# A change to a kernel

A Trainium2 kernel in raw Bass for eight cores. Each change is traced through the code before it is run; then its result is given, and at the end why.

## The inputs

From the reference program:

~~~python
D_MODEL = 1024
BATCH = 8
SEQ = 4096
DEPTH = 1
DEC_BATCH = 8
DEC_SEQ = 64
CHUNK = 64
HEAD_DIM = 64
SSM_WIDTH = D_MODEL // 2
SSM_HEADS = SSM_WIDTH // HEAD_DIM
SSM_GROUPS = 2
D_STATE = 128
CONV_W = 4
CONV_DIM = SSM_WIDTH + 2 * SSM_GROUPS * D_STATE
ATTN_WIDTH = D_MODEL - SSM_WIDTH
ATTN_HEADS = ATTN_WIDTH // HEAD_DIM
KV_HEADS = 2
Q_PER_KV = ATTN_HEADS // KV_HEADS
WINDOW = 128
WIN_CHUNKS = WINDOW // CHUNK
D_FF = 256 * math.ceil(8 * D_MODEL / (3 * 256))
IN_COLS = SSM_WIDTH + CONV_DIM + SSM_HEADS + ATTN_WIDTH + 2 * KV_HEADS * HEAD_DIM
V_COL_START = IN_COLS - KV_HEADS * HEAD_DIM
LN_EPS = 1e-5
RMS_EPS = 1e-5
DEEPNORM_ALPHA = (2.0 * DEPTH) ** 0.25
DEEPNORM_BETA = (8.0 * DEPTH) ** -0.25
def setup_inputs(seed: int = 0) -> dict:
    key = jax.random.key(seed)
    ks = jax.random.split(key, 24)
    f32 = jnp.float32
    def nrm(k, shape, scale):
        return scale * jax.random.normal(k, shape, f32)
    x_prompt = nrm(ks[0], (BATCH, SEQ, D_MODEL), 1.0)
    x_sample = nrm(ks[1], (DEC_BATCH, DEC_SEQ, D_MODEL), 1.0)
    state_conv = nrm(ks[2], (DEPTH, DEC_BATCH, CONV_W - 1, CONV_DIM), 1.0)
    state_ssm = nrm(ks[3], (DEPTH, DEC_BATCH, SSM_HEADS, HEAD_DIM, D_STATE), 0.1)
    cache_k = nrm(ks[4], (DEPTH, DEC_BATCH, WINDOW, KV_HEADS, HEAD_DIM), 1.0)
    cache_v = nrm(ks[5], (DEPTH, DEC_BATCH, WINDOW, KV_HEADS, HEAD_DIM), 1.0)
    w_in = nrm(ks[6], (DEPTH, D_MODEL, IN_COLS), D_MODEL ** -0.5)
    w_in = w_in * jnp.where(jnp.arange(IN_COLS) >= V_COL_START, DEEPNORM_BETA, 1.0).astype(f32)
    conv_w = nrm(ks[7], (DEPTH, CONV_W, CONV_DIM), CONV_W ** -0.5)
    conv_b = nrm(ks[8], (DEPTH, CONV_DIM), 0.01)
    dt0 = jnp.exp(jax.random.uniform(ks[9], (DEPTH, SSM_HEADS), f32, math.log(1e-3), math.log(1e-1)))
    dt_bias = dt0 + jnp.log(-jnp.expm1(-dt0))
    a_log = jnp.log(jax.random.uniform(ks[10], (DEPTH, SSM_HEADS), f32, 1.0, 16.0))
    d_skip = 1.0 + nrm(ks[11], (DEPTH, SSM_HEADS), 0.1)
    ssm_norm_w = 1.0 + nrm(ks[12], (DEPTH, SSM_WIDTH), 0.02)
    attn_sinks = nrm(ks[13], (DEPTH, ATTN_HEADS), 0.5)
    w_out = nrm(ks[14], (DEPTH, D_MODEL, D_MODEL), DEEPNORM_BETA * D_MODEL ** -0.5)
    ln1_g = 1.0 + nrm(ks[15], (DEPTH, D_MODEL), 0.02)
    ln1_b = nrm(ks[16], (DEPTH, D_MODEL), 0.02)
    w_gate = nrm(ks[17], (DEPTH, D_MODEL, D_FF), D_MODEL ** -0.5)
    w_up = nrm(ks[18], (DEPTH, D_MODEL, D_FF), D_MODEL ** -0.5)
    w_down = nrm(ks[19], (DEPTH, D_FF, D_MODEL), DEEPNORM_BETA * D_FF ** -0.5)
    ln2_g = 1.0 + nrm(ks[20], (DEPTH, D_MODEL), 0.02)
    ln2_b = nrm(ks[21], (DEPTH, D_MODEL), 0.02)
    return {'x_prompt': x_prompt, 'x_sample': x_sample, 'state_conv': state_conv, 'state_ssm': state_ssm,
            'cache_k': cache_k, 'cache_v': cache_v, 'w_in': w_in, 'conv_w': conv_w, 'conv_b': conv_b,
            'dt_bias': dt_bias, 'a_log': a_log, 'd_skip': d_skip, 'ssm_norm_w': ssm_norm_w,
            'attn_sinks': attn_sinks, 'w_out': w_out, 'ln1_g': ln1_g, 'ln1_b': ln1_b, 'w_gate': w_gate,
            'w_up': w_up, 'w_down': w_down, 'ln2_g': ln2_g, 'ln2_b': ln2_b}
~~~

## The kernel

This version passes the check below. Parts that the changes do not touch are left out, as marked.

~~~python
import numpy as np
import ml_dtypes
from contextlib import ExitStack
import concourse.bass as bass
import concourse.mybir as mybir
from concourse.bass_utils import run_bass_kernel_spmd
F32 = mybir.dt.float32
BF16 = mybir.dt.bfloat16
F32R = mybir.dt.float32r
AF = mybir.ActivationFunctionType
ALU = mybir.AluOpType
ALPHA = 2.0 ** 0.25
LN_EPS = 1e-5
RMS_EPS = 1e-5
IDF, TRI, MST, ONE, CW, CBI, DTB, ALOG, SNK, TOKM, MHALF = 0, 128, 256, 384, 512, 544, 552, 560, 568, 576, 577
G1C, B1C, DSK, WN, L1G, L1B, L2G, L2B, NCF = 584, 592, 600, 608, 1120, 2144, 3168, 4192, 5216
IDB, BIAS, NCB = 0, 128, 2176
NPC, RING = 43, 6
P_Z, P_Q, P_KV, P_X, P_G, P_D = 0, 2, 4, 5, 9, 31
FIRST = (5, 6, 7, 8, 4, 2, 3, 0, 1)
def interleave(main, side, first=0):
    out, n, done = [], len(main) - first, 0
    for k, item in enumerate(main):
        out.append(item)
        if k >= first:
            due = len(side) * (k - first + 1) // n
            out += side[done:due]
            done = due
    return out + side[done:]
def build(NP=32):
    nc = bass.Bass("TRN2", target_bir_lowering=False)
    TALL = NP * 128
    NT = NP // 4 + 1
    LAST = NT - 1
    NB = [1] + [4] * (NP // 4)
    def g0(t):
        return 4 * t - 3 if t else 0
    def row0(t, b):
        return (4 * (t - 1) + b) * 128
    def din(name, shape, dt=F32):
        return nc.dram_tensor(name, shape, dt, kind="ExternalInput").ap()
    def dout(name, shape, dt=F32):
        return nc.dram_tensor(name, shape, dt, kind="ExternalOutput").ap()
# ... lines 44 to 64 left out
    wscr = nc.dram_tensor("wscr", [NPC, 128, 2048], BF16, kind="Internal").ap()
    wscr_v = [wscr[i].rearrange("p (k c) -> p k c", c=256) for i in range(NPC)]
    es = ExitStack()
    with es:
        def sb(name, shape, dt=F32):
            return es.enter_context(nc.sbuf_tensor("sb_" + name, shape, dt))
        def sem(name):
            return es.enter_context(nc.semaphore(name))
# ... lines 73 to 77 left out
        slots = [sb(f"slot{i}", [128, 8, 256], BF16) for i in range(RING)]
# ... lines 79 to 82 left out
        act_b = sb("act", [128, 22, 512], BF16)
        act_s = sb("act_s", [128, 22, 64], BF16)
# ... lines 85 to 89 left out
        def sample(*dims):
            n, o = int(np.prod(dims)), taken[0]
            taken[0] += n
            ap = free_b[:, o:o + n]
            return ap if len(dims) == 1 else ap.rearrange("p (a b) -> p a b", b=dims[1])
# ... lines 95 to 100 left out
        UPP = sb("up", [128, 8, 512], BF16)
        UQ = sb("uq", [128, 4, 512], BF16)
        UZ = sb("uz", [128, 4, 512], BF16)
# ... lines 104 to 106 left out
        MT = [pre_ld[:, 1024 + 512 * i:1536 + 512 * i].bitcast(BF16).rearrange("p (h l) -> p h l", h=8)
              for i in range(2)]
        L_t = sb("L", [128, 8, 128])
        L = L_t[:]
# ... lines 111 to 120 left out
        S = sb("S", [128, 512])
# ... lines 122 to 129 left out
        PT = [xT[:, 2 * i:2 * i + 2, :] for i in range(2)]
# ... lines 131 to 143 left out
        def ln_small(k):
            return {n_: sb(f"{k}_{n_}", [128, w]) for n_, w in (("st", 12), ("mv", 2), ("ve", 1), ("rstd", 1), ("nmr", 1))}
        ln1 = [ln_small(f"l1{i}") for i in range(5)]
        ln2 = [ln_small(f"l2{i}") for i in range(5)]
        def ix(t, b):
            return b if t else 4
        def nd(t):
            return 5 if t == 1 else 4
        def rows(t, b):
            return hb[t % 2][b] if t else hbS
        def cols(b):
            return slice(b * 128, (b + 1) * 128)
        def x_of(t, kc, b):
            return xT[:, kc, cols(b)] if t else xT_s[:, kc, :]
        def up_of(t, c, b):
            return UPP[:, c, cols(b)] if t else UPP_s[:, c, :]
        def pre_of(t):
            return Upre if t else Upre_s
        def decay_of(t):
            return decay if t else decay_s
        def MT_of(t, par):
            return MT[par] if t else MT_s
        def e_of(t, k, b):
            n8 = nd(t if t else 1) * 8
            o = k * n8 + 8 * ix(t, b)
            return edt[:, o:o + 8]
        banks = [es.enter_context(nc.psum_tensor(f"bank{2 * i}", [128, 1024], F32)) for i in range(4)]
        def bank(k):
            return banks[k // 2][:, k % 2 * 512:(k % 2 + 1) * 512]
        def pair(k):
            return banks[k // 2][:]
        def cfc(off, n):
            return cf[:, off:off + n]
# ... lines 177 to 180 left out
        evac = [sem(f"bank{i}_emptied") for i in range(8)]
        pe_xt, pe_z, pe_zh, pe_q, pe_k, pe_v, pe_kvo, pe_dt, pe_x, pe_tail, pe_ht = map(sem, (
            "pe_xt", "pe_z", "pe_zh", "pe_q", "pe_k", "pe_v", "pe_kvo", "pe_dt", "pe_x", "pe_tail", "pe_ht"))
        pe_cum, pe_sc, pe_pv, pe_fa, pe_seg, pe_ya, pe_st, pe_so, pe_mt, pe_oa, pe_gu, pe_dn, pe_ini, pe_gus, pe_hts = map(sem, (
            "pe_cum", "pe_sc", "pe_pv", "pe_fa", "pe_seg", "pe_ya", "pe_st", "pe_so", "pe_mt", "pe_oa", "pe_gu",
            "pe_dn", "pe_ini", "pe_gus", "pe_hts"))
        act_ab, act_tap, act_silu, act_dt, act_edt, act_sb, act_sq, act_n1, act_n2, act_kvo = map(sem, (
            "act_ab", "act_tap", "act_silu", "act_dt", "act_edt", "act_sb", "act_sq", "act_n1", "act_n2", "act_kvo"))
        dve_init, dve_kvh, dve_hal, dve_halo, dve_cv, dve_dt, dve_dtA, dve_cum, dve_L, dve_xdt, dve_xdte, dve_MT = map(
# ... lines 190 to 201 left out
        d_slot = [sem(f"d_slot{i}") for i in range(RING)]
        d_xb = [sem(f"d_xb{i}") for i in range(4)]
        d_x = [sem(f"d_x{i}") for i in range(4)]
        d_y = [[sem(f"d_y{j}{i}") for i in range(4)] for j in range(2)]
        def chunks(w):
            return 8 if w < P_D or (w - P_D) % 3 < 2 else 6
        def mixer_slots(t):
            blocks = ([(0, 0)] if t == 1 else []) + [(t, b) for b in range(4)]
            slots_ = []
            steps = [("L", 0, None), ("sc", 0, 0), ("ya", 1, None), ("fa", 0, None), ("sc", 0, 1), ("bb", 1, None),
                     ("oa", 2, None), ("seg", 0, None), ("st", 1, None), ("pv", 0, None), ("gn", 1, None),
                     ("MT", 0, None), ("ob", 2, None), ("mt", 1, None)]
            if t == 1:
                steps.insert(2, ("mt", 2, None))
                steps.pop()
            for k in range(len(blocks) + 2):
                s_ = []
                for st, lag, half in steps:
                    if 0 <= k - lag < len(blocks):
                        tt, b = blocks[k - lag]
                        s_.append((st, tt, b if half is None else 2 * b + half))
                        if st == "st" and (tt, b) in ((0, 0), (LAST, 3)):
                            s_.append(("so", tt, 0))
                slots_.append(s_)
            return slots_
        def projections(t):
            out = [("kvh", t, 0)]
            for st, n in (("z", 2), ("q", 2), ("k", 1), ("v", 1), ("dt", 1), ("kvo", 1), ("hal", 1), ("x", 4)):
                if st != "kvo" or t == LAST:
                    out += [(st, t, i) for i in range(n)]
            return out
        def first_projections():
# ... lines 234 to 247 left out
            return out
        def norm2(t):
            return [(t, b) for b in range(4)] + ([(0, 0)] if t == 1 else [])
        ORDER = [("xb", 0, 0), ("xb", 1, 0), ("xt", 0, 0)] + [("xt", 1, c) for c in range(4)]
        left = []
        for t in range(1, NT + 1):
# ... lines 254 to 275 left out
            ORDER += interleave(gu, conv) if gu else conv
            if t + 1 < NT:
                ORDER.append(("xb", t + 1, 0))
            dn = [("dn", t - 1, u) for u in range(8 * nd(t - 1))] if t > 1 else []
            before_stage = {"dtb": 2, "ya": 1, "oa": 1, "pv": 1, "mt": 3}
            xts = [("xt", t + 1, c) for c in range(4)] if t + 1 < NT else []
            if t < NT:
                ms = mixer_slots(t)
# ... lines 284 to 295 left out
                ORDER += interleave(queue[:-2], xts) + queue[-2:] if len(queue) > 2 else xts + queue
                ORDER += last
            else:
                ORDER += dn
        for st in ("la", "lb"):
            ORDER += [(st,) + p for p in norm2(LAST)]
        seq, stage_count = {}, {}
        for item in ORDER:
            stage_count[item[0]] = stage_count.get(item[0], 0) + 1
            seq[item] = stage_count[item[0]]
        def no(st, t, i=0):
            return seq[(st, t, i)]
        LOADS, load_no, slot_sum = [], {}, []
        for it in range(1, NT + 1):
            for t, ws in ((it, range(P_G) if it > 1 else FIRST), (it - 1, range(P_G, NPC))):
                if 1 <= t < NT:
                    for w in ws:
                        n = load_no[(t, w)] = len(LOADS)
                        LOADS.append((t, w))
                        slot_sum.append((slot_sum[n - RING] if n >= RING else 0) + 16 * (n >= P_G + RING))
        def group(w):
            return ((w - P_G) // 2, 2) if w < P_D else (11 + (w - P_D) // 3, 3)
        def slot_of(t, w):
            return load_no[(max(t, 1), w)] % RING
        def piece_here(e, t, w):
            n = load_no[(max(t, 1), w)]
            if n < P_G + RING:
                e.wait_ge(d_first[w], 16 if n < P_G else 32)
            else:
                e.wait_ge(d_slot[n % RING], slot_sum[n])
        def used(t, w):
            if w < 2:
                return pe_z, no("z", t, w)
            if w < 4:
                return pe_q, 2 * no("q", t, w - 2)
            if w == P_KV:
                if t in (1, LAST):
                    return pe_kvo, 1 if t == 1 else 2
                return pe_v, no("v", t)
            if w < P_G:
                return (pe_tail, 4 + w - P_X + 1) if t == LAST else (pe_x, 2 * no("x", t, w - P_X))
            if w < P_D:
                i, up = (w - P_G) // 2, (w - P_G) % 2
                return (pe_gus, 2 * i + 1 + up) if t == 1 else (pe_gu, 4 * no("gu", t, i) - 1 + up)
            return pe_dn, no("dn", t, 2 * ((w - P_D) // 3 * nd(t) + nd(t)) - 1) // 2
        def kbs(gb):
            return [1] if gb == 1 else [0, 1]
        HN, n = {}, 0
        for st, t, i in ORDER:
# ... lines 345 to 349 left out
        EV, BK = {}, {}
        def ev_part(key, less):
            return EV[key][0], EV[key][1] - less
        def sp_program():
# ... lines 354 to 358 left out
            e.dma_start(out=kvtok[:, 128:256], in_=cv_d[:, :]).then_inc(d_ini, 16)
            e.dma_start(out=sbuf_s[:], in_=sinit_d[:, :]).then_inc(d_ini, 16)
            def load(n):
                t, w = LOADS[n]
                e.wait_ge(*used(*LOADS[n - RING]))
                if w < P_G:
                    e.wait_ge(d_store[w], 16)
                elif t == 1:
                    e.wait_ge(d_conv[group(w)[0]], 16 * group(w)[1])
                nk = chunks(w)
                e.dma_start(out=slots[n % RING][:, 0:nk, :], in_=wscr_v[w][:, 0:nk, :]).then_inc(d_slot[n % RING], 16)
            def store(w):
                piece_here(e, 1, w)
                e.dma_start(out=wscr_v[w], in_=slots[slot_of(1, w)][:]).then_inc(d_store[w], 16)
            def load_x(t):
                for b in range(4):
                    if t >= 3:
                        e.wait_ge(d_y[t % 2][b], 16 * ((t - 1) // 2))
                    r0 = row0(t, b)
                    e.dma_start(out=hb[t % 2][b][:], in_=x_d[r0:r0 + 128, :]).then_inc(d_x[b], 16)
# ... lines 379 to 381 left out
            load_x(1)
            e.dma_start(out=cf[:, L1G:], in_=cf_d[:, L1G:]).then_inc(d_rows, 16)
            for n in range(P_G + RING, len(LOADS)):
                t, w = LOADS[n]
                if w == P_D and t + 1 < NT:
                    load_x(t + 1)
                load(n)
            e.wait_ge(d_out, 16 * 2)
# ... lines 390 to 393 left out
            for j in range(2):
                for b in range(4):
                    e.wait_ge(d_y[j][b], 16 * len(range(2 - j, NT, 2)))
        def pool_program():
            e = nc.gpsimd
            def convert(w):
                n = chunks(w) * 256
                e.dma_start(out=wscr[w][:, 0:n], in_=wp_d[w][:, 0:n]).then_inc(d_conv[group(w)[0]], 16)
            def rsqrt(var, s, mine, n):
                e.tensor_scalar(out=s["ve"][:], in0=var, scalar1=LN_EPS, scalar2=None, op0=ALU.add).then_inc(mine, 1)
                e.wait_ge(mine, n + 1)
                e.tensor_tensor(out=s["rstd"][:], in0=s["ve"][:], in1=mhalf, op=ALU.pow).then_inc(mine, 1)
                e.wait_ge(mine, n + 2)
                e.tensor_scalar(out=s["nmr"][:], in0=s["mv"][:, 0:1], scalar1=s["rstd"][:], scalar2=-1.0, op0=ALU.mult,
                                op1=ALU.mult).then_inc(mine, 1)
            def affine(dst, gcol, bcol, mine, n):
                e.tensor_tensor(out=dst[:], in0=dst[:], in1=cfc(gcol, 1024), op=ALU.mult).then_inc(mine, 1)
                e.wait_ge(mine, n + 1)
                e.tensor_tensor(out=dst[:], in0=dst[:], in1=cfc(bcol, 1024), op=ALU.add).then_inc(mine, 1)
            def load_cast(w):
                n = load_no[(1, w)]
                if n >= RING:
                    e.wait_ge(*used(1, LOADS[n - RING][1]))
                    e.wait_ge(d_store[LOADS[n - RING][1]], 16)
                e.dma_start(out=slots[n % RING][:].rearrange("p k c -> p (k c)"), in_=wp_d[w]).then_inc(d_first[w], 16)
            def load_again(n):
                w, old = LOADS[n][1], LOADS[n - RING][1]
                e.wait_ge(*used(1, old))
                e.wait_ge(d_store[old], 16)
                e.wait_ge(d_store[w], 16)
                e.dma_start(out=slots[n % RING][:], in_=wscr_v[w]).then_inc(d_first[w], 16)
            def load_rows(t):
                for b in range(4):
                    r0 = row0(t, b)
                    e.dma_start(out=xb[:, b, :], in_=x_d[r0:r0 + 128, :]).then_inc(d_xb[b], 16)
            l1n, l2n, hn, yn = [0], [0], [0], [0]
            for st, t, i in ORDER:
                gb = g0(t) + i
                if st == "xb":
# ... lines 433 to 435 left out
                    else:
                        if t > 2:
                            e.wait_ge(pe_gu, 4 * no("gu", t - 2, 10))
                        if t != 2:
                            load_rows(t)
# ... lines 441 to 455 left out
                elif st == "gu" and t == 1:
                    if i > 1:
                        e.wait_ge(pe_gu, 4 * no("gu", 1, i - 2))
                    for w in range(P_D + i, P_D + i + 1) if i else range(P_D, P_D + 2):
                        convert(w + (i > 0))
# ... lines 461 to 470 left out
                elif st == "bb":
                    par = gb % 2
                    e.wait_ge(act_sq, 2 * (gb + 1))
                    e.tensor_scalar(out=rms[par][:], in0=rss[par][:], scalar1=1.0 / 256, scalar2=RMS_EPS, op0=ALU.mult,
                                    op1=ALU.add).then_inc(pool_rms, 1)
                    e.wait_ge(pool_rms, 2 * gb + 1)
                    e.tensor_tensor(out=rrs[par][:], in0=rms[par][:], in1=cf[:, MHALF:MHALF + 2],
# ... lines 478 to 505 left out
        def pe_program():
            e = nc.tensor
            def claim(ks, key, n=1):
                for k in ks:
                    if released[k]:
                        e.wait_ge(*released[k])
                emptied[ks[0]] += n
                for k in ks:
                    released[k] = (evac[ks[0]], emptied[ks[0]])
                EV[key], BK[key] = released[ks[0]], ks[0]
                return ks[0]
            rot = {"dense": 0, "pair": 0, "ht": 0, "dn": 0, "gu": 0}
            def dense(key, n=1):
                rot["dense"] += 1
                return bank(claim([rot["dense"] % 4], key, n))
            def two(key, n=1, tail_=False):
                rot["pair"] += 1
                k = 2 + 2 * (rot["pair"] % 3) if not tail_ else 4 + 2 * (rot["pair"] % 2)
                return claim([k, k + 1], key, n)
            e.wait_ge(d_cb, 16)
            for st, t, i in ORDER:
# ... lines 527 to 693 left out
                elif st == "so":
                    e.wait_ge(*EV[("st", t, nb - 1)])
                    k = two(("so", t))
                    for c in range(4):
                        m = e.transpose(bank(k)[:, cols(c)], S[:, cols(c)], ident_f)
                    m.then_inc(pe_so, 1)
                elif st == "mt":
                    e.wait_ge(dve_gn, 2 * no("gn", t, i))
                    e.wait_ge(*EV[("pv", t, i)])
                    k = two(("mt", t, i))
                    pt = bank(k).bitcast(BF16)
                    for c in range(4):
                        e.transpose(pt[:, cols(c)], gn[par][:, cols(c)], ident_b)
                    for c in range(4):
                        m = e.transpose(pt[:, cols(4 + c)], att[par][:, cols(c)], ident_b)
                    m.then_inc(pe_mt, 1)
                elif st == "oa":
                    e.wait_ge(*EV[("mt", t, i)])
                    if gb == 0:
                        e.wait_ge(d_wout, 16)
                    k = two(("oa", t, i), 1, i == 3)
                    for dh in range(2):
                        for kc in range(8):
                            m = e.matmul(bank(k + dh), mix[par][:, kc, :], wout[:, kc, dh * 512:(dh + 1) * 512],
                                         start=kc == 0, stop=kc == 7)
                    m.then_inc(pe_oa, 1)
                elif st == "ht":
                    if i == 0:
# ... lines 722 to 727 left out
                elif st == "hts":
                    rot["ht"] += 1
                    pt = bank(claim([4 + rot["ht"] % 4], ("hts", 0)))
                    for c in range(8):
                        m = e.transpose(pt[:, c * 64:(c + 1) * 64], hbS[0:64, cols(c)], ident_f[0:64, 0:64])
                    m.then_inc(pe_hts, 1)
                elif st == "gu":
                    if i == 0:
# ... lines 736 to 739 left out
                    for jj in range(2):
                        for up in range(2):
# ... lines 742 to 745 left out
                            for kc in range(8):
                                m = e.matmul(pt, sl[:, kc, cols(jj)], hT[:, kc, :], start=kc == 0, stop=kc == 7)
                            m.then_inc(pe_gu, 1)
                    if t == 1:
                        if i == 0:
# ... lines 751 to 753 left out
                        for up in range(2):
                            sl = slots[slot_of(t, P_G + 2 * i + up)]
                            for jj in range(2):
                                o = (2 * up + jj) * 64
                                for kc in range(8):
                                    m = e.matmul(pt[:, o:o + 64], sl[:, kc, cols(jj)], hTs[:, kc, :], start=kc == 0,
                                                 stop=kc == 7)
                            m.then_inc(pe_gus, 1)
                elif st == "dn":
                    u, half = i // 2, i % 2
                    dq, b = u // nd(t), u % nd(t)
                    if i == 0:
                        e.wait_ge(*EV[("gu", t, 21, 1)])
                        if t == 1:
                            e.wait_ge(*EV[("gus", 10)])
                    if b == 0:
                        for fp in range(2 * half, 2 + half):
                            piece_here(e, t, P_D + 3 * dq + fp)
                    if half == 0:
                        rot["dn"] += 1
                        claim([rot["dn"] % 2], ("dn", t, u))
                    pt = bank(BK[("dn", t, u)])
                    for f in range(11 * half, 11 + 11 * half):
                        w_ = slots[slot_of(t, P_D + 3 * dq + f // 8)][:, f % 8, :]
                        if b < 4:
                            m = e.matmul(pt[:, 0:256], act_b[:, f, cols(b)], w_, start=f == 0, stop=f == 21)
                        else:
                            m = e.matmul(pt[0:64, 0:256], act_s[:, f, :], w_, start=f == 0, stop=f == 21)
                    if half:
                        m.then_inc(pe_dn, 1)
        def act_program():
            e = nc.scalar
            e.wait_ge(d_cf, 16)
            e.activation(out=Ab[:], in_=cfc(ALOG, 8), func=AF.Exp).then_inc(act_ab, 1)
            e.activation(out=esink[:], in_=cfc(SNK, 8), func=AF.Exp).then_inc(act_ab, 1)
            for st, t, i in ORDER:
# ... lines 790 to 830 left out
                elif st == "kvo":
# ... lines 832 to 837 left out
                    e.wait_ge(*EV[("kvo", t)])
                    e.nop().then_inc(act_kvo, 1)
                elif st == "x":
                    if i == 0:
# ... lines 842 to 970 left out
        def dve_program():
# ... lines 972 to 986 left out
            def stats(src, s, mine, n):
                for hh in range(2):
                    e.bn_stats(out=s["st"][:, hh * 6:(hh + 1) * 6], in_=src[:, hh * 512:(hh + 1) * 512]).then_inc(mine, 1)
                e.wait_ge(mine, n + 2)
                e.bn_aggr(out=s["mv"][:], in_=s["st"][:]).then_inc(mine, 1)
            for st, t, i in ORDER:
# ... lines 993 to 1144 left out
                    e.tensor_tensor(out=S[:], in0=bank(BK[("st", t, i)]), in1=S[:], op=ALU.add).then_inc(
                        EV[("st", t, i)][0], 1)
# ... lines 1147 to 1155 left out
                elif st == "bb":
                    e.wait_ge(*EV[("ya", t, i)])
                    e.tensor_tensor(out=F1[par][:], in0=F2[par], in1=UZ[:, i, :] if t else UZ_s,
                                    op=ALU.mult).then_inc(dve_g, 1)
                elif st == "gn":
                    e.wait_ge(pool_rms, 2 * (gb + 1))
                    if gb > 1:
                        e.wait_ge(pe_mt, gb - 1)
                    for g in range(2):
                        e.scalar_tensor_tensor(out=gn[par][:, g * 256:(g + 1) * 256],
                                               in0=F1[par][:, g * 256:(g + 1) * 256], scalar=rrs[par][:, g:g + 1],
                                               in1=cf[:, WN + g * 256:WN + (g + 1) * 256], op0=ALU.mult,
                                               op1=ALU.mult).then_inc(dve_gn, 1)
                elif st == "pv":
                    n = 2 * gb
                    e.wait_ge(pe_pv, gb + 1)
                    po = pair(BK[("pv", t, i)]).rearrange("p (h d) -> p h d", h=8)
                    e.tensor_tensor(out=den[:], in0=po[:, :, 64], in1=esink[:], op=ALU.add).then_inc(dve_den, 1)
                    e.wait_ge(dve_den, n + 1)
                    e.reciprocal(out=rcp[:], in_=den[:]).then_inc(dve_den, 1)
                    e.wait_ge(dve_den, n + 2)
                    if gb > 1:
                        e.wait_ge(pe_mt, gb - 1)
                    e.tensor_tensor(out=h3(att[par][:]), in0=po[:, :, 0:64],
                                    in1=rcp[:].unsqueeze(2).broadcast_to([128, 8, 64]), op=ALU.mult).then_inc(
                        EV[("pv", t, i)][0], 1)
                elif st == "oa":
                    e.wait_ge(pe_oa, gb + 1)
                    if t:
                        e.wait_ge(d_x[i], 16 * t)
# ... lines 1186 to 1188 left out
                    e.scalar_tensor_tensor(out=h[:], in0=h[:], scalar=ALPHA, in1=pair(BK[("oa", t, i)]), op0=ALU.mult,
                                           op1=ALU.add).then_inc(EV[("oa", t, i)][0], 1)
                    e.wait_ge(*EV[("oa", t, i)])
                    stats(h, ln1[ix(t, i)], dve_l1, l1n[0])
                    l1n[0] += 3
                elif st == "ht" and i % 2 == 1:
                    e.wait_ge(pe_ht, no("ht", t, i))
                    e.tensor_scalar(out=hT[:, i, :], in0=bank(BK[("ht", t, i)]), scalar1=cf[:, G1C + i:G1C + i + 1],
                                    scalar2=cf[:, B1C + i:B1C + i + 1], op0=ALU.mult,
                                    op1=ALU.add).then_inc(EV[("ht", t, i)][0], 1)
                elif st == "hts":
                    e.wait_ge(pe_hts, 1)
                    e.wait_ge(d_so, 16)
                    ps = bank(BK[("hts", 0)]).rearrange("p (c t) -> p c t", c=8)
                    tmp = sbuf_s[:].rearrange("p (c t) -> p c t", c=8)
                    e.tensor_tensor(out=tmp, in0=ps, in1=cfc(G1C, 8).unsqueeze(2).broadcast_to([128, 8, 64]),
                                    op=ALU.mult).then_inc(EV[("hts", 0)][0], 1)
                    e.wait_ge(*EV[("hts", 0)])
                    e.tensor_tensor(out=hTs[:], in0=tmp, in1=cfc(B1C, 8).unsqueeze(2).broadcast_to([128, 8, 64]),
                                    op=ALU.add).then_inc(dve_hts, 2)
                elif st == "gu":
                    for jj in range(2):
                        j = 2 * i + jj
                        e.wait_ge(pe_gu, 4 * no("gu", t, i) - 2 + 2 * jj)
                        e.wait_ge(*EV[("gu", t, j, 0)])
                        if t == 1 and j == 0:
                            e.wait_ge(d_tail, 16)
                        e.tensor_tensor(out=act_b[:, j, :], in0=sg[jj], in1=bank(BK[("gu", t, j, 1)]),
                                        op=ALU.mult).then_inc(EV[("gu", t, j, 1)][0], 1)
                    if t == 1:
                        e.wait_ge(*ev_part(("gus", i), 1))
                        e.tensor_tensor(out=act_s[:, 2 * i:2 * i + 2, :], in0=sg_s[:],
                                        in1=bank(BK[("gus", i)])[:, 128:256].rearrange("p (a b) -> p a b", a=2),
                                        op=ALU.mult).then_inc(EV[("gus", i)][0], 1)
                elif st == "dn" and i % 2:
                    u = i // 2
                    dq, b = u // nd(t), u % nd(t)
                    e.wait_ge(pe_dn, no("dn", t, i) // 2)
                    if dq == 0:
                        e.wait_ge(pool_h, HN[(t, b) if b < 4 else (0, 0)])
                    h, p1 = (hb[t % 2][b], 128) if b < 4 else (hbS, 64)
                    h = h[0:p1, dq * 256:(dq + 1) * 256]
                    e.scalar_tensor_tensor(out=h, in0=h, scalar=ALPHA, in1=bank(BK[("dn", t, u)])[0:p1, 0:256],
                                           op0=ALU.mult, op1=ALU.add).then_inc(EV[("dn", t, u)][0], 1)
                elif st == "lb" and t == LAST and i % 2 == 0:
                    h = rows(t, i)
                    e.wait_ge(act_n2, no("lb", t, i))
                    e.tensor_tensor(out=h[:], in0=h[:], in1=cfc(L2G, 1024), op=ALU.mult).then_inc(dve_y, 1)
                    e.wait_ge(dve_y, i + 1)
                    e.tensor_tensor(out=h[:], in0=h[:], in1=cfc(L2B, 1024), op=ALU.add).then_inc(dve_y, 1)
                elif st == "la":
                    u = 3 * nd(t) + i if t else 3 * nd(1) + 4
                    e.wait_ge(*EV[("dn", max(t, 1), u)])
                    stats(rows(t, i), ln2[ix(t, i)], dve_l2, l2n[0])
                    l2n[0] += 3
        pe_program()
# ... lines 1245 to 1279 left out
def _pieces(w_in, w_gate, w_up, w_down):
    def cut(a):
        return a.reshape(-1, 128, 256).transpose(1, 0, 2).reshape(128, -1)
    wq = w_in[:, 1544:2056].reshape(1024, 2, 4, 64).transpose(0, 2, 1, 3).reshape(1024, 512)
    wp = np.zeros((NPC, 128, 2048), np.float32)
    for w, c0 in ((0, 0), (1, 256), (4, 2056), (5, 512), (6, 768), (7, 1024), (8, 1280)):
        wp[w] = cut(w_in[:, c0:c0 + 256])
    for j in range(2):
        wp[P_Q + j] = cut(wq[:, j * 256:(j + 1) * 256])
    for i in range(11):
        wp[P_G + 2 * i] = cut(w_gate[:, i * 256:(i + 1) * 256])
        wp[P_G + 2 * i + 1] = cut(w_up[:, i * 256:(i + 1) * 256])
    for dq in range(4):
        for fp in range(3):
            a = cut(w_down[fp * 1024:(fp + 1) * 1024, dq * 256:(dq + 1) * 256])
            wp[P_D + 3 * dq + fp, :, :a.shape[1]] = a
    return wp
_NC_CACHE = {}
def _run(NP, x_prompt, x_sample, state_conv, state_ssm, cache_k, cache_v, w_in, conv_w, conv_b, dt_bias,
         a_log, d_skip, ssm_norm_w, attn_sinks, w_out, ln1_g, ln1_b, w_gate, w_up, w_down, ln2_g, ln2_b):
    f = np.float32
    ncores = x_prompt.shape[0]
    cf, cb = _consts()
    cf[:, CW:CW + 32] = np.asarray(conv_w[0], f).reshape(4, 8, 128).transpose(2, 1, 0).reshape(128, 32)
    cf[:, CBI:CBI + 8] = np.asarray(conv_b[0], f).reshape(8, 128).T
    cf[:, DTB:DTB + 8] = np.broadcast_to(np.asarray(dt_bias[0], f), (128, 8))
    cf[:, ALOG:ALOG + 8] = np.broadcast_to(np.asarray(a_log[0], f), (128, 8))
    cf[:, DSK:DSK + 8] = np.broadcast_to(np.asarray(d_skip[0], f), (128, 8))
    cf[:, WN:WN + 512] = np.broadcast_to(np.asarray(ssm_norm_w[0], f), (128, 512))
    cf[:, L1G:L1G + 1024] = np.broadcast_to(np.asarray(ln1_g[0], f), (128, 1024))
    cf[:, L1B:L1B + 1024] = np.broadcast_to(np.asarray(ln1_b[0], f), (128, 1024))
    cf[:, L2G:L2G + 1024] = np.broadcast_to(np.asarray(ln2_g[0], f), (128, 1024))
    cf[:, L2B:L2B + 1024] = np.broadcast_to(np.asarray(ln2_b[0], f), (128, 1024))
    cf[:, SNK:SNK + 8] = np.broadcast_to(np.asarray(attn_sinks[0], f), (128, 8))
    cf[:, G1C:G1C + 8] = np.asarray(ln1_g[0], f).reshape(8, 128).T
    cf[:, B1C:B1C + 8] = np.asarray(ln1_b[0], f).reshape(8, 128).T
    if NP not in _NC_CACHE:
        _NC_CACHE[NP] = build(NP)
    nc = _NC_CACHE[NP]
    w_in0 = np.asarray(w_in[0], f)
    shared = {"wp": _pieces(w_in0, np.asarray(w_gate[0], f), np.asarray(w_up[0], f), np.asarray(w_down[0], f)),
              "w_out": np.ascontiguousarray(np.asarray(w_out[0], f).reshape(8, 128, 1024).transpose(1, 0, 2)).reshape(128, 8192),
              "w_dt": np.ascontiguousarray(w_in0[:, 1536:1544].reshape(8, 128, 8).transpose(1, 0, 2)).reshape(128, 64),
              "cf": cf, "cb": cb}
    in_maps = []
    for c in range(ncores):
        m = dict(shared)
        m["x"] = np.ascontiguousarray(x_prompt[c], f)
        m["xs"] = np.ascontiguousarray(x_sample[c], f)
        m["halo_s"] = np.ascontiguousarray(np.asarray(state_conv[0, c], f).reshape(3, 8, 128).transpose(2, 1, 0)).reshape(128, 24)
        m["sinit"] = np.ascontiguousarray(np.asarray(state_ssm[0, c], f).reshape(4, 128, 128).transpose(1, 0, 2)).reshape(128, 512)
        m["ck"] = np.ascontiguousarray(np.asarray(cache_k[0, c], f).reshape(128, 128))
        m["cv"] = np.ascontiguousarray(np.asarray(cache_v[0, c], f).reshape(128, 128))
        in_maps.append(m)
    res = run_bass_kernel_spmd(nc, in_maps, core_ids=list(range(ncores)))
    R = res.results
    def ssm(a):
        return np.asarray(a, f).reshape(128, 4, 128).transpose(1, 0, 2).reshape(8, 64, 128)
    y_p = np.stack([np.asarray(r["y"], f) for r in R])
    y_s = np.stack([np.asarray(r["ys"], f) for r in R])
    conv_p = np.stack([np.asarray(r["conv_p"], f) for r in R])[None]
    ssm_p = np.stack([ssm(r["ssm_p"]) for r in R])[None]
    k_p = np.stack([np.asarray(r["k_p"], f).reshape(128, 2, 64) for r in R])[None]
    v_p = np.stack([np.asarray(r["v_p"], f).reshape(128, 2, 64) for r in R])[None]
    conv_s = np.stack([np.asarray(r["conv_s"], f) for r in R])[None]
    ssm_s = np.stack([ssm(r["ssm_s"]) for r in R])[None]
    k_s = np.stack([np.asarray(r["k_s"], f).reshape(128, 2, 64) for r in R])[None]
    v_s = np.stack([np.asarray(r["v_s"], f).reshape(128, 2, 64) for r in R])[None]
    return (y_p, y_s, conv_p, ssm_p, k_p, v_p, conv_s, ssm_s, k_s, v_s)
def kernel(**inputs):
    inputs = {k: np.asarray(v) for k, v in inputs.items()}
    NP = inputs["x_prompt"].shape[1] // 128
    return _run(NP, **inputs)
~~~

## The check

Each version is built for the chip and then run in the instruction-level simulator with its race detector on. The run must end, and the outputs must be finite and agree with the reference within bounds. A version can fail by a data race, a semaphore race, a deadlock, NaN or inf, wrong values, a read of memory that it has not written, or a refusal by the build. The simulator fills memory that was never written with NaN and refuses most reads of bytes that still belong to an earlier tile. The race detector takes semaphore waits and drains, with what follows from them, as order. Queue order serves between TensorE's matmuls and transposes, except in the row-tile case below; on another engine it does not order a compute instruction's write after an earlier compute instruction's read, whatever the distance. It also counts as data races, when nothing orders them, two engines on one PSUM bank and 32-partition quadrant, reads included; two matmuls from different row tiles of one tiling mode into one bank and quadrant; and two Pool instructions in which different Q7 cores both read or both write the same 16 partitions, the cores being counted from each operand's start partition. A wait on an engine's compute instruction covers its earlier compute instructions. Most reads of SBUF or PSUM bytes last written under another tensor's name are refused, padding included.

## Change 1, to the kernel above

~~~diff
--- before.py
+++ after.py
@@ -181,9 +181,9 @@
         evac = [sem(f"bank{i}_emptied") for i in range(8)]
         pe_xt, pe_z, pe_zh, pe_q, pe_k, pe_v, pe_kvo, pe_dt, pe_x, pe_tail, pe_ht = map(sem, (
             "pe_xt", "pe_z", "pe_zh", "pe_q", "pe_k", "pe_v", "pe_kvo", "pe_dt", "pe_x", "pe_tail", "pe_ht"))
-        pe_cum, pe_sc, pe_pv, pe_fa, pe_seg, pe_ya, pe_st, pe_so, pe_mt, pe_oa, pe_gu, pe_dn, pe_ini, pe_gus, pe_hts = map(sem, (
+        pe_cum, pe_sc, pe_pv, pe_fa, pe_seg, pe_ya, pe_st, pe_so, pe_mt, pe_oa, pe_gu, pe_dn, pe_ini, pe_gus, pe_hts, pe_dl = map(sem, (
             "pe_cum", "pe_sc", "pe_pv", "pe_fa", "pe_seg", "pe_ya", "pe_st", "pe_so", "pe_mt", "pe_oa", "pe_gu",
-            "pe_dn", "pe_ini", "pe_gus", "pe_hts"))
+            "pe_dn", "pe_ini", "pe_gus", "pe_hts", "pe_dl"))
         act_ab, act_tap, act_silu, act_dt, act_edt, act_sb, act_sq, act_n1, act_n2, act_kvo = map(sem, (
             "act_ab", "act_tap", "act_silu", "act_dt", "act_edt", "act_sb", "act_sq", "act_n1", "act_n2", "act_kvo"))
         dve_init, dve_kvh, dve_hal, dve_halo, dve_cv, dve_dt, dve_dtA, dve_cum, dve_L, dve_xdt, dve_xdte, dve_MT = map(
@@ -203,8 +203,15 @@
         d_xb = [sem(f"d_xb{i}") for i in range(4)]
         d_x = [sem(f"d_x{i}") for i in range(4)]
         d_y = [[sem(f"d_y{j}{i}") for i in range(4)] for j in range(2)]
-        def chunks(w):
-            return 8 if w < P_D or (w - P_D) % 3 < 2 else 6
+        def columns(w):
+            return 2048 if w < P_D or (w - P_D) % 6 < 5 else 1024
+        def down_items(t):
+            first = [(q // 2, q % 2, fp, 0) for q in range(4) for fp in range(6)]
+            second = [(ps, dh, fp, 1) for ps, dh, fp, _ in first]
+            out = first[:2]
+            for n in range(24):
+                out += [second[n]] + first[n + 2:n + 3]
+            return out + ([(2, dh, fp, 0) for dh in range(2) for fp in range(6)] if t == 1 else [])
         def mixer_slots(t):
             blocks = ([(0, 0)] if t == 1 else []) + [(t, b) for b in range(4)]
             slots_ = []
@@ -276,8 +283,8 @@
             ORDER += interleave(gu, conv) if gu else conv
             if t + 1 < NT:
                 ORDER.append(("xb", t + 1, 0))
-            dn = [("dn", t - 1, u) for u in range(8 * nd(t - 1))] if t > 1 else []
-            before_stage = {"dtb": 2, "ya": 1, "oa": 1, "pv": 1, "mt": 3}
+            dn = [("dn", t - 1, n) for n in range(len(down_items(t - 1)))] if t > 1 else []
+            before_stage = {"dtb": 2, "ya": 2, "oa": 1, "st": 1, "pv": 2, "mt": 4}
             xts = [("xt", t + 1, c) for c in range(4)] if t + 1 < NT else []
             if t < NT:
                 ms = mixer_slots(t)
@@ -296,9 +303,9 @@
                 ORDER += interleave(queue[:-2], xts) + queue[-2:] if len(queue) > 2 else xts + queue
                 ORDER += last
             else:
-                ORDER += dn
+                ORDER += dn[:32] + [(st, LAST, b) for st in ("la", "lb") for b in range(2)] + dn[32:]
         for st in ("la", "lb"):
-            ORDER += [(st,) + p for p in norm2(LAST)]
+            ORDER += [(st, LAST, b) for b in (2, 3)]
         seq, stage_count = {}, {}
         for item in ORDER:
             stage_count[item[0]] = stage_count.get(item[0], 0) + 1
@@ -307,23 +314,36 @@
             return seq[(st, t, i)]
         LOADS, load_no, slot_sum = [], {}, []
         for it in range(1, NT + 1):
-            for t, ws in ((it, range(P_G) if it > 1 else FIRST), (it - 1, range(P_G, NPC))):
+            for t, ws in ((it, range(P_G) if it > 1 else FIRST), (it - 1, range(P_G, NPC)), (it - 1, range(P_D, NPC)),
+                          (it - 1, range(P_D, NPC) if it == 2 else ())):
                 if 1 <= t < NT:
                     for w in ws:
-                        n = load_no[(t, w)] = len(LOADS)
-                        LOADS.append((t, w))
+                        ps = sum((t, w, p) in load_no for p in range(3))
+                        n = load_no[(t, w, ps)] = len(LOADS)
+                        LOADS.append((t, w, ps))
                         slot_sum.append((slot_sum[n - RING] if n >= RING else 0) + 16 * (n >= P_G + RING))
         def group(w):
             return ((w - P_G) // 2, 2) if w < P_D else (11 + (w - P_D) // 3, 3)
-        def slot_of(t, w):
-            return load_no[(max(t, 1), w)] % RING
-        def piece_here(e, t, w):
-            n = load_no[(max(t, 1), w)]
+        def slot_of(t, w, ps=0):
+            return load_no[(max(t, 1), w, ps)] % RING
+        def piece_here(e, t, w, ps=0):
+            n = load_no[(max(t, 1), w, ps)]
             if n < P_G + RING:
                 e.wait_ge(d_first[w], 16 if n < P_G else 32)
             else:
                 e.wait_ge(d_slot[n % RING], slot_sum[n])
-        def used(t, w):
+        DN = [down_items(t) for t in range(NT)]
+        dn_use, dn_done, n_use, n_done = {}, {}, 0, 0
+        for st, t, i in ORDER:
+            if st == "dn":
+                ps, dh, fp, which = DN[t][i]
+                if which or ps == 2:
+                    n_use += 1
+                    dn_use[(t, P_D + 6 * dh + fp, ps)] = n_use
+                if fp == 5:
+                    n_done += which == 0 and ps < 2
+                    dn_done[(t, i)] = (pe_dl, n_use) if which or ps == 2 else (pe_dn, n_done)
+        def used(t, w, ps=0):
             if w < 2:
                 return pe_z, no("z", t, w)
             if w < 4:
@@ -337,7 +357,7 @@
             if w < P_D:
                 i, up = (w - P_G) // 2, (w - P_G) % 2
                 return (pe_gus, 2 * i + 1 + up) if t == 1 else (pe_gu, 4 * no("gu", t, i) - 1 + up)
-            return pe_dn, no("dn", t, 2 * ((w - P_D) // 3 * nd(t) + nd(t)) - 1) // 2
+            return pe_dl, dn_use[(t, w, ps)]
         def kbs(gb):
             return [1] if gb == 1 else [0, 1]
         HN, n = {}, 0
@@ -359,14 +379,15 @@
             e.dma_start(out=kvtok[:, 128:256], in_=cv_d[:, :]).then_inc(d_ini, 16)
             e.dma_start(out=sbuf_s[:], in_=sinit_d[:, :]).then_inc(d_ini, 16)
             def load(n):
-                t, w = LOADS[n]
+                t, w, _ = LOADS[n]
                 e.wait_ge(*used(*LOADS[n - RING]))
                 if w < P_G:
                     e.wait_ge(d_store[w], 16)
                 elif t == 1:
                     e.wait_ge(d_conv[group(w)[0]], 16 * group(w)[1])
-                nk = chunks(w)
-                e.dma_start(out=slots[n % RING][:, 0:nk, :], in_=wscr_v[w][:, 0:nk, :]).then_inc(d_slot[n % RING], 16)
+                nk = columns(w)
+                e.dma_start(out=slots[n % RING][:].rearrange("p k c -> p (k c)")[:, 0:nk],
+                            in_=wscr[w][:, 0:nk]).then_inc(d_slot[n % RING], 16)
             def store(w):
                 piece_here(e, 1, w)
                 e.dma_start(out=wscr_v[w], in_=slots[slot_of(1, w)][:]).then_inc(d_store[w], 16)
@@ -382,8 +403,8 @@
             load_x(1)
             e.dma_start(out=cf[:, L1G:], in_=cf_d[:, L1G:]).then_inc(d_rows, 16)
             for n in range(P_G + RING, len(LOADS)):
-                t, w = LOADS[n]
-                if w == P_D and t + 1 < NT:
+                t, w, ps = LOADS[n]
+                if w == P_D and ps == 0 and t + 1 < NT:
                     load_x(t + 1)
                 load(n)
             e.wait_ge(d_out, 16 * 2)
@@ -397,7 +418,7 @@
         def pool_program():
             e = nc.gpsimd
             def convert(w):
-                n = chunks(w) * 256
+                n = columns(w)
                 e.dma_start(out=wscr[w][:, 0:n], in_=wp_d[w][:, 0:n]).then_inc(d_conv[group(w)[0]], 16)
             def rsqrt(var, s, mine, n):
                 e.tensor_scalar(out=s["ve"][:], in0=var, scalar1=LN_EPS, scalar2=None, op0=ALU.add).then_inc(mine, 1)
@@ -411,7 +432,7 @@
                 e.wait_ge(mine, n + 1)
                 e.tensor_tensor(out=dst[:], in0=dst[:], in1=cfc(bcol, 1024), op=ALU.add).then_inc(mine, 1)
             def load_cast(w):
-                n = load_no[(1, w)]
+                n = load_no[(1, w, 0)]
                 if n >= RING:
                     e.wait_ge(*used(1, LOADS[n - RING][1]))
                     e.wait_ge(d_store[LOADS[n - RING][1]], 16)
@@ -760,26 +781,24 @@
                                                  stop=kc == 7)
                             m.then_inc(pe_gus, 1)
                 elif st == "dn":
-                    u, half = i // 2, i % 2
-                    dq, b = u // nd(t), u % nd(t)
+                    ps, dh, fp, which = DN[t][i]
                     if i == 0:
                         e.wait_ge(*EV[("gu", t, 21, 1)])
                         if t == 1:
                             e.wait_ge(*EV[("gus", 10)])
-                    if b == 0:
-                        for fp in range(2 * half, 2 + half):
-                            piece_here(e, t, P_D + 3 * dq + fp)
-                    if half == 0:
-                        rot["dn"] += 1
-                        claim([rot["dn"] % 2], ("dn", t, u))
-                    pt = bank(BK[("dn", t, u)])
-                    for f in range(11 * half, 11 + 11 * half):
-                        w_ = slots[slot_of(t, P_D + 3 * dq + f // 8)][:, f % 8, :]
-                        if b < 4:
-                            m = e.matmul(pt[:, 0:256], act_b[:, f, cols(b)], w_, start=f == 0, stop=f == 21)
-                        else:
-                            m = e.matmul(pt[0:64, 0:256], act_s[:, f, :], w_, start=f == 0, stop=f == 21)
-                    if half:
+                    if which == 0:
+                        piece_here(e, t, P_D + 6 * dh + fp, ps)
+                    if fp == 0:
+                        claim([which if ps < 2 else dh], ("dn", t, ps, dh, which))
+                    pt = bank(BK[("dn", t, ps, dh, which)])
+                    w_ = slots[slot_of(t, P_D + 6 * dh + fp, ps)][:].rearrange("p k c -> p (k c)")
+                    for f in range(4 * fp, min(4 * fp + 4, 22)):
+                        a = act_s[:, f, :] if ps == 2 else act_b[:, f, cols(2 * ps + which)]
+                        m = e.matmul(pt[0:64] if ps == 2 else pt, a, w_[:, (f - 4 * fp) * 512:(f - 4 * fp + 1) * 512],
+                                     start=f == 0, stop=f == 21)
+                    if which or ps == 2:
+                        m.then_inc(pe_dl, 1)
+                    elif fp == 5:
                         m.then_inc(pe_dn, 1)
         def act_program():
             e = nc.scalar
@@ -1220,16 +1239,16 @@
                         e.tensor_tensor(out=act_s[:, 2 * i:2 * i + 2, :], in0=sg_s[:],
                                         in1=bank(BK[("gus", i)])[:, 128:256].rearrange("p (a b) -> p a b", a=2),
                                         op=ALU.mult).then_inc(EV[("gus", i)][0], 1)
-                elif st == "dn" and i % 2:
-                    u = i // 2
-                    dq, b = u // nd(t), u % nd(t)
-                    e.wait_ge(pe_dn, no("dn", t, i) // 2)
-                    if dq == 0:
+                elif st == "dn" and DN[t][i][2] == 5:
+                    ps, dh, _, which = DN[t][i]
+                    b = 2 * ps + which
+                    e.wait_ge(*dn_done[(t, i)])
+                    if dh == 0:
                         e.wait_ge(pool_h, HN[(t, b) if b < 4 else (0, 0)])
                     h, p1 = (hb[t % 2][b], 128) if b < 4 else (hbS, 64)
-                    h = h[0:p1, dq * 256:(dq + 1) * 256]
-                    e.scalar_tensor_tensor(out=h, in0=h, scalar=ALPHA, in1=bank(BK[("dn", t, u)])[0:p1, 0:256],
-                                           op0=ALU.mult, op1=ALU.add).then_inc(EV[("dn", t, u)][0], 1)
+                    h = h[0:p1, dh * 512:(dh + 1) * 512]
+                    e.scalar_tensor_tensor(out=h, in0=h, scalar=ALPHA, in1=bank(BK[("dn", t, ps, dh, which)])[0:p1, :],
+                                           op0=ALU.mult, op1=ALU.add).then_inc(EV[("dn", t, ps, dh, which)][0], 1)
                 elif st == "lb" and t == LAST and i % 2 == 0:
                     h = rows(t, i)
                     e.wait_ge(act_n2, no("lb", t, i))
@@ -1237,8 +1256,7 @@
                     e.wait_ge(dve_y, i + 1)
                     e.tensor_tensor(out=h[:], in0=h[:], in1=cfc(L2B, 1024), op=ALU.add).then_inc(dve_y, 1)
                 elif st == "la":
-                    u = 3 * nd(t) + i if t else 3 * nd(1) + 4
-                    e.wait_ge(*EV[("dn", max(t, 1), u)])
+                    e.wait_ge(*EV[("dn", t, i // 2, 1, i % 2) if t else ("dn", 1, 2, 1, 0)])
                     stats(rows(t, i), ln2[ix(t, i)], dve_l2, l2n[0])
                     l2n[0] += 3
         pe_program()
@@ -1289,10 +1307,11 @@
     for i in range(11):
         wp[P_G + 2 * i] = cut(w_gate[:, i * 256:(i + 1) * 256])
         wp[P_G + 2 * i + 1] = cut(w_up[:, i * 256:(i + 1) * 256])
-    for dq in range(4):
-        for fp in range(3):
-            a = cut(w_down[fp * 1024:(fp + 1) * 1024, dq * 256:(dq + 1) * 256])
-            wp[P_D + 3 * dq + fp, :, :a.shape[1]] = a
+    for dh in range(2):
+        for fp in range(6):
+            a = w_down[fp * 512:(fp + 1) * 512, dh * 512:(dh + 1) * 512]
+            a = a.reshape(-1, 128, 512).transpose(1, 0, 2).reshape(128, -1)
+            wp[P_D + 6 * dh + fp, :, :a.shape[1]] = a
     return wp
 _NC_CACHE = {}
 def _run(NP, x_prompt, x_sample, state_conv, state_ssm, cache_k, cache_v, w_in, conv_w, conv_b, dt_bias,
~~~

### Trace

1. The hunks in order.
 - A semaphore `pe_dl` is added.
 - `chunks` gives way to `columns` (2048, or 1024 when `(w-P_D)%6==5`), and `down_items(t)` lists the down-projection work.
 - The number of `dn` items and `before_stage` change.
 - The tail runs la/lb for blocks 0 and 1 after `dn[:32]`.
 - `LOADS` entries become (t, w, ps), with the 12 down pieces loaded twice, and three times for t=1.
 - `dn_use` and `dn_done` are built, and `used` takes `ps`.
 - SP `load` copies flat columns, and `load_x` fires only at ps 0.
 - Pool `convert` and `load_cast` follow the new names.
 - PE `dn` uses banks 0 and 1 with 512-column outputs.
 - DVE `dn` and `la` are re-keyed.
 - `_pieces` cuts w_down into 512x512 pieces.

2. Weight layout. D_FF is 256*11 = 2816 = 22*128. Piece (dh, fp) holds rows fp*512 and up, with `a[p, k*512+c]` = row fp*512+128k+p. PE reads f = 4fp+k at columns k*512. For fp=5, f is 20 and 21, so columns 0..1023 are read. `columns` gives 1024 for w=36 and w=42, which are exactly the fp=5 pieces. Convert, load and read therefore cover the same bytes; the unwritten tail of wscr and the stale tail of the slot are never read.

3. Operands. `pt` is 512 fp32 = 2 KiB, one bank, which the Trainium skill's PSUM page sets as the limit for one matmul. The stationary operand is `act_b[:, f, cols(...)]`, 128x128, or `act_s[:, f, :]`, 128x64 with `pt[0:64]`. The DVE update takes h from SBUF and one PSUM tensor, which is legal. SBUF does not grow, and one semaphore is added.

4. Item order. `out` is first0, first1, second0, first2, second1, ..., first23, second22, second23. That is 48 items, or 60 for t=1. Does a second run before its piece is awaited? second[n] is at index 2+2n and first[n] at 2n-1 (n≥2), so the `which == 0` wait in `piece_here` always precedes it on PE.

5. Accumulation. Bank 0 holds which=0 and bank 1 which=1, so the two groups open together are in different banks and `start` of one cannot clear the other. At q=1, first[6] comes after first[5] and second[4]; it claims bank 0 and waits for the DVE evacuation of q=0. In ORDER that evacuation is at item first[5], which needs earlier PE work and, through `pool_h`, Pool's `ha` work, both ahead of it in ORDER, so no cycle arises there. For ps=2 the banks are 0 (dh 0) and 1 (dh 1), each claimed after q=3's group.

6. Completion counts. PE increments `pe_dl` under `which or ps == 2`, else `pe_dn` at fp 5. The precomputation raises `n_use` under the same condition, and `n_done` under `which == 0 and ps < 2` at fp 5. For q=0 the first evacuation waits pe_dn 1, and the which=1 one waits pe_dl 6. For t=1, 24 seconds and 12 sample items make pe_dl 36. The last item of t=2 is 60. The counts agree.

7. Slot reuse. LOADS begins with 9 FIRST pieces (n=0..8), then t=2 projections n=9..17, then t=1 gate/up n=18..39, down ps 0 n=40..51, ps 1 n=52..63, ps 2 n=64..75. `sum((t, w, p) in load_no ...)` gives 0, 1, 2 in turn. PE consumes in that order. Load 46 waits for `used` of n=40, the last reader (second[0], pe_dl 1). Item first[6] needs load 46, and second[0] precedes it at index 2, so the ring of six never starves. At the last trip no load follows the LAST pieces. `load_cast` and `load_again` take element [1] of the triple, with w below P_G, so `used` keeps its old branch.

8. Slot semaphores. A new load on a slot is issued after the old piece's PE use, which followed PE's wait on the old full total. Thus two DMAs do not share a slot's semaphore in flight. `d_conv` groups of three pieces still total 48, with `convert` called for 31..42 once each.

9. Row buffers. `load_x(t+1)` is gated by `w == P_D and ps == 0`, so it happens once per t and `d_x[i] >= 16*t` still holds. `pool_h` is awaited at dh=0, and dh=1 of the same block is later on DVE. The two halves write disjoint columns.

10. Does `la` see both halves? For b=0 it waits on the evac[0] value of dh=1, beyond that of dh=0 on the same semaphore. For the sample it waits on evac[1] from dh=1; dh=0 was released through evac[0] by an earlier DVE instruction, and a wait on an engine's compute instruction covers its earlier compute instructions. `stats` is therefore ordered.

11. The tail. second[11], the last of ps 0, is index 24, inside `dn[:32]`. At the la/lb pair the open groups belong to blocks 2 and 3 (q=2), while the statistics touch blocks 0 and 1. `dve_y` for i=0 waits 1 and for i=2 waits 3, matching two increments per even block. The (0,0) entry that `norm2` adds matters only when LAST is 1; here NP is 32 and LAST is 8.

12. Reuse of act_b. DVE `gu` of the next tile waits on `pe_gu`, raised by a PE matmul issued after this tile's `dn` matmuls. The PSUM page says matmuls complete in program order, so the write after read is ordered, and act_s has only the one use.

13. Do stages placed between open dn items claim banks 0 or 1? A claim of an open bank would wait for an evacuation of a group not yet finished, and hang. Printed mixer stages `mt`, `oa` and `so` use `two`, banks 2..7. Earlier, dn was also open between halves across stages: `before_stage` gave `ya`, `oa` and `pv` one item each. The exposure is longer now, six items rather than two, and both banks are open at once. The bank of `xt`, interleaved into the remaining queue, is in the left-out lines, as is the queue code. If `xt` took the `dense` rotation over 0..3 it could hit an open bank; nothing printed shows that it does, so this stays a doubt.

14. Weighing. Layout, counts, slot ring and LN order all close on printed lines. The riskiest new access is reloading a slot while the lagging second group still reads it, closed by `return pe_dl, dn_use[(t, w, ps)]`. The residue is a deadlock through a claim of bank 0 or 1 in unseen stages. The forecast is that it passes.

Verdict before the run: it passes the check (chance of passing: 71 in 100).

### Result

The version passed the check. It also gave the right result on a Trainium2 chip.

## Why change 1 passed

A near version failed with a data race:

~~~text
PsumBankConflict: PSUM bank conflict (core 0): DVE READ(bank0) and the earlier PE WRITE(bank0) both use PSUM bank 1, partitions 0-31, and nothing orders them: the earlier instruction is PE instruction #1941 and engine DVE is only synchronized with PE instructions through #1935.
Prior Instruction I-2446 :  PE Matmult out=[dt.float32@bank0_set+512:[[1024, 128], [1, 512]]] in=[dt.bfloat16@sb_slot3_set+512:[[2048, 128], [1, 512]], dt.bfloat16@sb_act_set+10880:[[11264, 128], [1, 128]]] start_tensor_calc=False stop_tensor_calc=True tile_size=(128, 128) tile_position=(0, 0)  update:S[pe_dl]++1
[cut]
~~~

From that version to this one:

~~~diff
--- before.py
+++ after.py
@@ -342,6 +342,6 @@
                     dn_use[(t, P_D + 6 * dh + fp, ps)] = n_use
                 if fp == 5:
-                    n_done += 1
-                    dn_done[(t, i)] = n_done
+                    n_done += which == 0 and ps < 2
+                    dn_done[(t, i)] = (pe_dl, n_use) if which or ps == 2 else (pe_dn, n_done)
         def used(t, w, ps=0):
             if w < 2:
@@ -799,6 +799,6 @@
                     if which or ps == 2:
                         m.then_inc(pe_dl, 1)
-                    if fp == 5:
-                        e.nop().then_inc(pe_dn, 1) if which or ps == 2 else m.then_inc(pe_dn, 1)
+                    elif fp == 5:
+                        m.then_inc(pe_dn, 1)
         def act_program():
             e = nc.scalar
@@ -1243,5 +1243,5 @@
                     ps, dh, _, which = DN[t][i]
                     b = 2 * ps + which
-                    e.wait_ge(pe_dn, dn_done[(t, i)])
+                    e.wait_ge(*dn_done[(t, i)])
                     if dh == 0:
                         e.wait_ge(pool_h, HN[(t, b) if b < 4 else (0, 0)])
~~~

The weakest point is how DVE learns that a lagging group is finished. Its last matmul must raise `pe_dl`, because `used` frees the slot with it, and it must also tell DVE that the bank is complete. In the near version the second signal was `e.nop().then_inc(pe_dn, 1)`. The Trainium skill's PSUM page states the rule: a nop runs on the sequencer, which waits only for earlier instructions to be dispatched, so its increment can fire while the matmul is in flight.

The message fits this. The prior instruction writes `bank0_set+512`, that is bank 1, with `stop_tensor_calc=True` and `update:S[pe_dl]++1`: it is the final matmul of a lagging group and carries no `pe_dn` increment. DVE is synchronized only through #1935, not #1941. The DVE side is likely the `scalar_tensor_tensor` that evacuates the bank.

The passing version waits on `(pe_dl, n_use)`, a count raised by that matmul itself, and `elif fp == 5` leaves `pe_dn` to the leading groups' own matmuls. For the first tile's first lagging group that count is 6, from second[5]. A wait on it covers the earlier matmuls too. The near version on a chip: not run.

The trace in hindsight. The forecast was right. Step 6 bears on this point: it matched `pe_dn` 1 and `pe_dl` 6 to the waits, but it checked values only. It did not say that each increment sits on the completing matmul rather than on a trailing nop, which is what the near version got wrong.

Step 4 is false at one point: "second[n] is at index 2+2n" gives 48 for n=23, while second[23] stands at index 47, directly after second[22] at 46. The order it argues for still holds.

Step 13's doubt about `xt` claiming an open bank rested on left-out lines; the pass in the simulator and the right result on the chip settle it for this build.

To carry over. When a change makes one matmul signal both slot reuse and bank completion, check that every wait for the bank rests on an increment attached to the group's last matmul, to a later matmul or to a drain, not to a nop issued after it with no covering wait or drain between.
